# A change to a kernel

A Trainium2 kernel in raw Bass. Each change is traced through the code before it is run; then its result is given, and at the end why.

## The inputs

From the reference program:

~~~python
D_MODEL = 1024
BATCH = 1
SEQ = 2048
DEPTH = 1
DEC_BATCH = 8
DEC_SEQ = 4
PAST_LEN = 16384
PAGE_SIZE = 128
MIX_W = D_MODEL
H_GLA = 4
DV_GLA = MIX_W // 2 // H_GLA
DK_GLA = DV_GLA // 2
GLA_RANK = 16
GLA_TAU = 16.0
H_GDN = 4
DK_GDN = MIX_W // 2 // H_GDN
DV_GDN = DK_GDN
GDN_CONV_W = 4
D_FF = ((8 * D_MODEL // 3) + 127) // 128 * 128
FFN_CONV_W = 3
CHUNK = 32
EPS = 1e-6
GLA_QK = H_GLA * DK_GLA
GLA_V = H_GLA * DV_GLA
GDN_QK = H_GDN * DK_GDN
GDN_V = H_GDN * DV_GDN
GDN_CONV_C = 2 * GDN_QK + GDN_V
IN_SIZES = [GLA_QK, GLA_QK, GLA_V, GLA_V, GLA_RANK, GDN_CONV_C, GDN_V, H_GDN, H_GDN]
N_IN = sum(IN_SIZES)
IN_IDX = list(np.cumsum(IN_SIZES)[:-1].tolist())
kernel_name = "hymba_gla_gdn_convffn_step"
_drawn_inputs = setup_inputs
def setup_inputs(seed: int = 0) -> dict:
    key = jax.random.key(seed)
    ks = jax.random.split(key, 24)
    nrm = jax.random.normal
    f32 = jnp.float32
    dt_min, dt_max = 0.001, 0.1
    dt0 = jnp.exp(jax.random.uniform(ks[13], (DEPTH, H_GDN), f32) * (np.log(dt_max) - np.log(dt_min)) + np.log(dt_min))
    return {
        "x_prompt": nrm(ks[0], (BATCH, SEQ, D_MODEL), f32),
        "x_sample": nrm(ks[1], (DEC_BATCH, DEC_SEQ, D_MODEL), f32),
        "state_gla": 0.3 * nrm(ks[2], (DEPTH, DEC_BATCH, H_GLA, DK_GLA, DV_GLA), f32),
        "state_gdn": 0.1 * nrm(ks[3], (DEPTH, DEC_BATCH, H_GDN, DK_GDN, DV_GDN), f32),
        "state_gdn_conv": nrm(ks[4], (DEPTH, DEC_BATCH, GDN_CONV_W - 1, GDN_CONV_C), f32),
        "state_ffn_conv": nrm(ks[5], (DEPTH, DEC_BATCH, FFN_CONV_W - 1, 2 * D_FF), f32),
        "norm1_g": 1.0 + 0.02 * nrm(ks[6], (DEPTH, D_MODEL), f32),
        "w_in": nrm(ks[7], (DEPTH, D_MODEL, N_IN), f32) * D_MODEL ** -0.5,
        "gla_w_a2": nrm(ks[8], (DEPTH, GLA_RANK, GLA_QK), f32) * GLA_RANK ** -0.5,
        "gla_b_a": 0.1 * nrm(ks[9], (DEPTH, GLA_QK), f32),
        "gla_norm_g": 1.0 + 0.02 * nrm(ks[10], (DEPTH, DV_GLA), f32),
        "gdn_conv_w": nrm(ks[11], (DEPTH, GDN_CONV_W, GDN_CONV_C), f32) * GDN_CONV_W ** -0.5,
        "gdn_a_log": jnp.log(jax.random.uniform(ks[12], (DEPTH, H_GDN), f32, 1.0, 16.0)),
        "gdn_dt_bias": dt0 + jnp.log(-jnp.expm1(-dt0)),
        "gdn_norm_g": 1.0 + 0.02 * nrm(ks[14], (DEPTH, DV_GDN), f32),
        "w_out": nrm(ks[15], (DEPTH, MIX_W, D_MODEL), f32) * MIX_W ** -0.5,
        "norm2_g": 1.0 + 0.02 * nrm(ks[16], (DEPTH, D_MODEL), f32),
        "w_up": nrm(ks[17], (DEPTH, D_MODEL, 2 * D_FF), f32) * D_MODEL ** -0.5,
        "ffn_conv_w": nrm(ks[18], (DEPTH, FFN_CONV_W, 2 * D_FF), f32) * FFN_CONV_W ** -0.5,
        "w_down": nrm(ks[19], (DEPTH, D_FF, D_MODEL), f32) * D_FF ** -0.5,
        "norm_f_g": 1.0 + 0.02 * nrm(ks[20], (D_MODEL,), f32),
    }
def setup_inputs(seed=0):
    import zlib
    import numpy as np
    out = dict(_drawn_inputs(seed))
    spreads = {}
    factors = {'gla_norm_g': 6.229, 'gdn_norm_g': 7.196, 'norm2_g': 2.864, 'norm_f_g': 2.95}
    for name, (base, spread) in spreads.items():
        noise = np.random.default_rng([zlib.crc32(name.encode()), seed]).standard_normal(out[name].shape)
        drawn = base * np.exp(spread * noise) if base else spread * noise
        out[name] = __import__('jax').numpy.asarray(drawn.astype(out[name].dtype))
    for name, factor in factors.items():
        out[name] = (out[name] * factor).astype(out[name].dtype)
    return out
~~~

## The kernel

This version passes the check below. Parts that the changes do not touch are left out, as marked.

~~~python
# ... lines 1 to 6 stand in the diff
I32 = mybir.dt.int32
ALU = mybir.AluOpType
ACT = mybir.ActivationFunctionType
AX_X = mybir.AxisListType.X
D = 1024
T = 2048
NB, TS = 8, 4
S = NB * TS
# ... lines 15 to 17 left out
H = 4
# ... lines 19 to 25 left out
GW = NIN // GROUPS
O_QA, O_VA, O_GA, O_LOW, O_QKV, O_Z, O_BETA, O_DEC = 0, 512, 1024, 1536, 1552, 3088, 3600, 3604
EPS = 1e-6
ABS_BITS = 0x7FFFFFFF
SPANS = [64, 32, 16, 8, 4, 2, 1]
NL = len(SPANS)
SAMPLE_LEVELS = [NL - 2, NL - 1]
# ... lines 33 to 39 stand in the diff
UB = 5
UW = ALL // UB
YT = TILES + 1
A_MQ_GLA, A_MK_GDN, A_TAPS, A_WU, A_X = 9216, 10240, 10752, 11588, 14080
# ... lines 44 to 51 left out
def mixers(nc, arena, s_states_out, x_prompt, x_sample, x_t, state_gla, state_gdn, state_conv, norm1_g, w_in, w_a2, b_a,
           gla_g, conv_w, a_log, dt_bias, gdn_g, w_out, norm2_g, resid, hn_t,
           gla_p, gdn_p, conv_p, gla_s, gdn_s, conv_s, w_up, ffn_taps):
    with ExitStack() as ctx:
        def sb(name, shape, dt=F32):
            return ctx.enter_context(nc.sbuf_tensor(name, shape, dt))
        bank = [ctx.enter_context(nc.psum_tensor(f"mixer_bank{i}", [C, 512], F32)) for i in range(8)]
        w = arena[:, :].rearrange("p (k n) -> p k n", k=KT)
        ident = sb("ident", [C, C])
        ones = sb("ones", [C, C])
        level = sb("level", [C, NL, C])
# ... lines 63 to 93 left out
        qka = sb("qka", [C, 4, C])
# ... lines 95 to 98 left out
        ke = ex
        qe = sb("qe", [C, NL, 2, C])
# ... lines 101 to 104 left out
        at = sb("at", [C, 2, 2, C])
# ... lines 106 to 125 left out
        xi, xit = (shared(qe_, i) for i in range(2))
        pp = (shared(qe_, 2), shared(ex_, 2))
# ... lines 128 to 153 left out
        def sem(name):
            taken.append(ctx.enter_context(nc.semaphore(name)))
            return taken[-1]
# ... lines 157 to 199 left out
        s_qe_made = sem("qe_made")
        s_at_done = sem("at_done")
        s_at_level = sem("at_level")
# ... lines 203 to 229 left out
        s_qk_done = sem("qk_done")
        s_ab_made = sem("ab_made")
        s_ltm_made = sem("ltm_made")
        s_pp_cleared = sem("pp_cleared")
# ... lines 234 to 239 stand in the diff
        s_og_done = sem("og_done")
        s_sg_done = sem("sg_done")
        s_sg_new = sem("sg_new")
        s_wt_done = sem("wt_done")
# ... lines 244 to 283 left out
        s_held = sem("held")
        block = ctx.enter_context(nc.Block())
        def heads(b):
            return bank[b][:, :].rearrange("p (h i) -> p h i", h=H)
        def ring(g):
            return 1 if g == 0 else g % 2
        def blocks(v, l, r):
            span = SPANS[l]
            if len(v.shape) == 2:
                return v.rearrange("p (b r i) -> p b r i", r=2, i=span)[:, :, r, :]
            return v.rearrange("p g (b r i) -> p g b r i", r=2, i=span)[:, :, :, r, :]
# ... lines 295 to 300 stand in the diff
        def _(sp):
            x_columns = x_t.rearrange("(k p) n -> p k n", p=C)
            sp.dma_start(xc[:, :, :], x_columns[:, :, 0:C]).then_inc(s_xc_loaded, 16)
            sp.dma_start(xt[:, :], x_prompt[0:C, :]).then_inc(s_x_loaded, 16)
            def w_group(g):
                cols = slice(g * GW, (g + 1) * GW)
                sp.dma_start(w[:, :, cols], w_in.rearrange("(k p) n -> p k n", p=C)[:, :, cols])\
# ... lines 308 to 319 left out
            for p in range(3):
                cols = slice(p * 512, p * 512 + 512)
                sp.dma_start(taps[p][0:4, :], conv_w[:, cols]).then_inc(s_taps_loaded, 16)
                sp.dma_start(taps[p][4:28, :], state_conv[:, cols]).then_inc(s_taps_loaded, 16)
# ... lines 324 to 329 left out
            def wo_chunks(j, last):
                for i in range(4, last):
                    sp.wait_ge(s_wo_used, 16 * j + i - 3)
                    wo_chunk(j, i)
            def out_stores(t, rows, columns, n, reload):
# ... lines 335 to 339 left out
                sp.sem_inc(s_held, 1)
# ... lines 341 to 353 left out
            with sp.Fori(1, TILES - 2) as t:
                before = sp.snap(t - 1)
# ... lines 356 to 359 left out
                sp.sem_inc(s_held, 1)
# ... lines 361 to 401 left out
            for g in range(2):
                for half, part, slot in X_PARTS:
                    c0 = 2 * N0 * g + N0 * part
# ... lines 405 to 429 left out
        def _(gp):
            gp.memset(ident[:, :], 0.0).then_inc(s_ident_made, 1)
# ... lines 432 to 444 left out
            for l, span in enumerate(SPANS):
                v = level[:, l, :].rearrange("p (b r i) -> p b r i", r=2, i=span)[:, :, 1, :]
# ... lines 447 to 449 left out
            def within(v, pattern, row, length, low):
                steps = pattern if low else [[-p, n] for p, n in pattern]
                return gp.affine_select(out=v, in_=v, compare_op=ALU.is_ge, fill=0.0,
                                        base=0 if low else length - 1, pattern=steps,
                                        channel_multiplier=row if low else -row)
            for low in (True, False):
# ... lines 456 to 458 left out
                for l, span in enumerate(SPANS):
                    v = level[:, l, :].rearrange("p (b r i) -> p b r i", r=2, i=span)[:, :, 1, :]
                    x = within(v, [[-2 * span, C // (2 * span)], [0, span]], 1, span, low)
# ... lines 462 to 464 left out
            gp.tensor_tensor(incl_s[:, :], ident[0:S, 0:S], level[0:S, la_, 0:S], ALU.add)\
# ... lines 466 to 471 left out
            def mixer(t, n, sample, out):
                N = S if sample else C
                levels = SAMPLE_LEVELS if sample else range(NL)
# ... lines 475 to 477 left out
                gp.sem_inc(s_held, 1)
# ... lines 479 to 484 left out
                gp.tensor_tensor(ug[0:N, :, 0:N], m[0:N, 0:N].unsqueeze(1).to_broadcast([N, H, N]),
                                 gg[0:N, :].unsqueeze(2).to_broadcast([N, H, N]), ALU.mult)\
                    .then_inc(s_ug_made, 1)
                inv = list(reversed(levels))
                base = NL * t
                for a, l in enumerate(inv):
                    gp.wait_ge(s_lt_made, n)
                    gp.wait_ge(s_p_done, base + a)
# ... lines 493 to 502 stand in the diff
            gp.wait_ge(s_proj_done, GROUPS * (TILES + 1))
            gp.memset(hs_gla[:, :, :, :], 0.0).then_inc(s_hs_cleared, 1)
            mixer(TILES, TILES + 1, True, True)
# ... lines 506 to 516 left out
        def _(pe):
            def project(m, part, N):
# ... lines 519 to 521 left out
                if quarter == 0:
                    if g in (1, 3):
                        pe.wait_ge(s_proj_out, GROUPS * (m - 1) + g - g // 2)
                    elif g == 2 and (not isinstance(m, int) or m >= 3):
                        pe.wait_ge(s_out_out, 2 * m - 4)
                    elif g >= 4:
# ... lines 528 to 530 left out
                for k in range(quarter * KT // 4, (quarter + 1) * KT // 4):
                    x = pe.matmul(bank[ring(g)][0:N, 0:GW], hnt[:, k, 0:N], w[:, k, g * GW:(g + 1) * GW],
# ... lines 533 to 535 left out
            def project_out(t, part, N, banks_free):
# ... lines 537 to 542 left out
                for k in range(quarter * KT // 4, (quarter + 1) * KT // 4):
                    i = 8 * e + k
                    pe.wait_ge(s_wo_loaded[i % 4], 64 * (t - 1) + 16 * (i // 4 + 1))
                    pe.matmul(bank[0][0:N, :], mixt[k // H][:, k % H, 0:N], wo[i % 4][:, :],
# ... lines 547 to 553 left out
            def turn_heads(t, N):
# ... lines 555 to 557 left out
                for g in range(4):
                    x = pe.transpose(heads(2)[:, g, 0:N], proj[0:N, g * C:(g + 1) * C], ident[0:N, 0:N])
# ... lines 560 to 562 left out
                pe.transpose(bank[6][0:RANK, 0:N], proj[0:N, O_LOW:O_LOW + RANK], ident[0:N, 0:N])\
                    .then_inc(s_turned, 1)
            def mixer(t, n, sample, fill, turn_y, following):
                N = S if sample else C
                levels = list(SAMPLE_LEVELS if sample else range(NL))
# ... lines 568 to 570 left out
                for p in range(3):
                    if p == 2:
                        pe.wait_ge(s_mix_out, 2 * t)
                    for g in range(4):
                        c0 = O_QKV + (4 * p + g) * C
                        x = pe.transpose(heads(3 + p)[:, g, 0:N], proj[0:N, c0:c0 + C], ident[0:N, 0:N])
# ... lines 577 to 582 left out
                fill(0, 2)
                pe.wait_ge(s_g_made, n)
                pe.matmul(bank[6][0:N, 128:128 + H], (incl_s if sample else incl)[0:N, 0:N], gg[0:N, :],
                          start=True, stop=True)
                pe.matmul(bank[6][0:N, 132:132 + H], (seq_s if sample else ones)[0:N, 0:N], gg[0:N, :],
                          start=True, stop=True).then_inc(s_gcum_done, 1)
                fill(2, 4)
# ... lines 590 to 595 left out
                else:
                    x = pe.matmul(bank[2][:, :], ones[:, :], ug[:, :, :].rearrange("p h i -> p (h i)"),
                                  start=True, stop=True)
                x.then_inc(s_grow_done, 1)
                fill(4, 9)
                half = (len(levels) + 1) // 2
                pe.wait_ge(s_qe_made, 2 * t + 1)
# ... lines 603 to 625 stand in the diff
                        for h in range(H):
                            x = pe.matmul(heads(3 + p)[:, h, 0:N], ones[:, :], th_s[:, 4 * p + h, :],
                                          start=True, stop=True)
                    else:
                        x = pe.matmul(bank[3 + p][:, :], ones[:, :],
# ... lines 631 to 633 left out
                fill(18, 20)
                pe.wait_ge(s_gcol_out, n)
                for g in range(2):
                    x = pe.transpose(bank[6][0:N, 256 + g * C:256 + (g + 1) * C], kl[:, g, 0:N], ident[:, :])
                x.then_inc(s_kl_turned, 1)
                pe.wait_ge(s_norm_ln, n)
                for h in range(H):
                    x = pe.transpose(heads(4)[0:N, h, :], cv[:, 8 + h, 0:N], ident[:, :])
                x.then_inc(s_v_turned, 1)
                def gla_out():
                    pe.wait_ge(s_va_copied, n)
                    pe.wait_ge(s_at_level, (NL + 1) * t + len(levels) + 1)
# ... lines 646 to 651 left out
                    for h in range(H):
                        pe.matmul(heads(6)[0:N, h, :], at[0:N, h % 2, h // 2, 0:N], va[0:N, h, :],
# ... lines 654 to 664 left out
                fill(20, 21)
                pe.wait_ge(s_qk_normed, n)
                for h in range(H):
                    x = pe.transpose(heads(3)[0:N, h, :], cv[:, 4 + h, 0:N], ident[:, :])
# ... lines 669 to 677 left out
                fill(21, 22)
# ... lines 679 to 690 left out
                def turn_mixed(g):
# ... lines 692 to 694 left out
                    for h in range(H):
                        x = pe.transpose(heads(7 - 2 * g)[:, h, 0:N], osq[g][0:N, h, :], ident[0:N, 0:N])
                    x.then_inc(s_mix_turned, 1)
                for a, l in enumerate(reversed(levels)):
                    new = pp[a % 2]
                    if a == 5:
                        turn_mixed(0)
                    pe.wait_ge(s_ltm_made, NL * t + a + 1)
                    pe.wait_ge(s_xi_new, (NL - 1) * t + a)
                    for h in range(H):
                        if a:
                            x = pe.matmul(packed(heads(5)[0:N, h, 0:N // 2], l), ltm[0:N, h, 0:N],
                                          blocks(xi[0:N, h, 0:N], l, 0), start=True, stop=True)
# ... lines 708 to 726 stand in the diff
                            x = pe.transpose(heads(4)[0:N, h, 0:N], new[0:N, h, 0:N], ident[0:N, 0:N])
                    x.then_inc(s_dx_done, 1)
                    fill(22 + 2 * a if a == 1 and not sample else 23 + 2 * a, 24 + 2 * a)
                if sample:
                    turn_mixed(0)
                inv_done = NL * t + len(levels)
                pe.wait_ge(s_xit_new, inv_done)
                for h in range(H):
                    x = pe.matmul(heads(5)[:, h, 0:N], kb[0:N, h, :], xit[0:N, h, 0:N], start=True, stop=True)
                x.then_inc(s_wt_done, 1)
                fill(36, 37)
# ... lines 738 to 744 left out
                for h in range(H):
                    pe.matmul(heads(2)[0:N, h, :], xit[0:N, h, 0:N], vb[0:N, h, :], start=True, stop=False)
# ... lines 747 to 754 left out
                fill(37, 38)
                pe.wait_ge(s_xi_new, (NL - 1) * t + len(levels) - 1)
# ... lines 757 to 823 left out
            def fills(t, m, banks_free):
                def fill(i, j):
                    for part in range(i, j):
                        if part < 16 and part % 2 == 0:
                            if t is not None:
                                project_out(t, part // 2, C, banks_free)
                        elif m is not None:
                            project(m, part // 2 if part < 16 else part - 8, C)
# ... lines 832 to 857 left out
        def _(act):
# ... lines 859 to 892 left out
            def mixer(t, n, sample, out, fill, front):
                N = S if sample else C
                levels = list(SAMPLE_LEVELS if sample else range(NL))
                act.wait_ge(s_turned, 5 * t + 2)
                act.wait_ge(s_a_done, t)
                act.copy(lowt[:, 0:N], bank[6][0:RANK, 0:N]).then_inc(s_low_out, 1)
# ... lines 899 to 924 left out
                act.wait_ge(s_at_done, ROUNDS * t)
                act.wait_ge(s_qe_made, 2 * t)
                act.mul(qka[:, 0:2, 0:N], heads(2)[:, 0:2, 0:N], DKA ** -0.5)
                act.copy(qka[:, 2:4, 0:N], heads(2)[:, 2:4, 0:N]).then_inc(s_qka_out, 1)
# ... lines 929 to 984 left out
                act.copy(ked[0:N, :], bank[6][0:N, 256:512]).then_inc(s_ked_out, 1)
# ... lines 986 to 1048 left out
            def fills(n, m):
                def fill(g):
                    if g == 0:
                        act.wait_ge(s_turned, 5 * n)
                    if g == 1:
                        act.wait_ge(s_va_copied, n)
                    if g == 2:
                        act.wait_ge(s_gates_silu, 2 * n)
                    if g == 7:
                        act.wait_ge(s_d_rel, n)
                        act.wait_ge(s_gates_tanh, 3 * n)
                    evacuate(m, g, C)
# ... lines 1061 to 1077 left out
        def _(dve):
            def front_out(m, N):
                dve.wait_ge(s_xc_loaded, 16 * m)
                dve.wait_ge(s_proj_done, GROUPS * (m - 1))
                dve.tensor_tensor(hnt[:, :, 0:N], xc[:, :, 0:N], g1[:, :].unsqueeze(2).to_broadcast([C, KT, N]),
                                  ALU.mult).then_inc(s_hn_out, 1)
            def evacuate_out(t, e, N):
# ... lines 1085 to 1088 left out
                dve.sem_inc(s_held, 1)
                cols = slice(e * 512, e * 512 + 512)
                dve.tensor_tensor(yo[0:N, cols], bank[0][0:N, :], xr[0:N, cols], ALU.add).then_inc(s_out_out, 1)
            def keep_y(t, N):
                dve.wait_ge(s_y_turned, t)
                dve.wait_ge(s_resid_stored, 16 * t)
                for b in range(2):
                    x = dve.tensor_tensor(hs[:, 4 * b:4 * b + 4, 0:N], heads(b)[:, :, 0:N],
                                          g2[:, 4 * b:4 * b + 4].unsqueeze(2).to_broadcast([C, 4, N]), ALU.mult)
                x.then_inc(s_hs_made, 1)
            def mixer(t, n, sample, out, front):
                N = S if sample else C
                levels = list(SAMPLE_LEVELS if sample else range(NL))
# ... lines 1102 to 1104 left out
                dve.sem_inc(s_held, 1)
                dve.tensor_tensor(drel[0:N, :], proj[0:N, O_DEC:O_DEC + H], dtb[0:N, :], ALU.add)\
                    .then_inc(s_d_rel, 1)
                dve.wait_ge(s_d_rel, n)
                dve.tensor_scalar(dabs[0:N, :].bitcast(I32), drel[0:N, :].bitcast(I32), ABS_BITS, None,
# ... lines 1110 to 1128 stand in the diff
                        dve.wait_ge(s_tap, 4 * t + tap)
                    for c in range(CT):
                        if sample:
                            src = cx[:, c, 0:NB * 7].rearrange("p (b i) -> p b i", b=NB)[:, :, tap:tap + TS]
# ... lines 1133 to 1169 left out
                for l in levels + [E_LAST]:
                    span = SPANS[l] if l < NL else (TS if sample else C)
                    width = 2 * span if l < NL else span
                    b = bcum[:, :, 0:N].rearrange("p g (b i) -> p g b i", i=width)
                    dve.tensor_tensor(ex[:, l, :, 0:N].rearrange("p g (b i) -> p g b i", i=width), b,
                                      b[:, :, :, span - 1:span].to_broadcast([C, 2, N // width, width]),
# ... lines 1176 to 1178 left out
                if sample:
                    for l in levels + [E_LAST, E_ZERO]:
# ... lines 1181 to 1190 left out
                dve.wait_ge(s_p_out, NL * t)
# ... lines 1192 to 1196 left out
                dve.tensor_copy(gcol[0:N, :], bank[6][0:N, 128:132])
                dve.tensor_copy(gend[0:N, :], bank[6][0:N, 132:136]).then_inc(s_gcol_out, 1)
# ... lines 1199 to 1203 left out
                half = (len(levels) + 1) // 2
                for some in (levels[:half], levels[half:]):
                    for l in some:
                        dve.tensor_tensor(blocks(qe[:, l, :, 0:N], l, 1), blocks(qka[:, 0:2, 0:N], l, 1),
                                          blocks(ex[:, l, :, 0:N], l, 1), ALU.mult)
                        x = dve.tensor_tensor(blocks(ke[:, l, :, 0:N], l, 0), blocks(qka[:, 2:4, 0:N], l, 0),
                                              blocks(ex[:, l, :, 0:N], l, 0), ALU.mult)
                    if l == levels[-1]:
                        dve.tensor_tensor(q0[:, :, 0:N], qka[:, 0:2, 0:N], ex[:, E_ZERO, :, 0:N], ALU.mult)
                        x = dve.tensor_tensor(kl[:, :, 0:N], qka[:, 2:4, 0:N], ex[:, E_LAST, :, 0:N], ALU.mult)
                    x.then_inc(s_qe_made, 1)
                for g, c0 in enumerate((O_GA, O_Z)):
                    dve.wait_ge(s_gates_tanh, 3 * t + g + 1)
                    dve.scalar_tensor_tensor(out=gate[0:N, g, :, :].rearrange("p h v -> p (h v)"),
                                             in0=gate[0:N, g, :, :].rearrange("p h v -> p (h v)"), scalar=1.0,
# ... lines 1219 to 1232 stand in the diff
                dve.wait_ge(s_conv_tanh, n)
                for p in range(3):
                    x = dve.scalar_tensor_tensor(out=cv[:, 4 * p:4 * p + 4, 0:N],
                                                 in0=tq[:, 4 * p:4 * p + 4, 0:N], scalar=1.0,
# ... lines 1237 to 1253 left out
                dve.tensor_tensor(dti[0:N, :, 0:N], dtt[0:N, :, 0:N],
                                  m_.unsqueeze(1).to_broadcast([N, H, N]), ALU.mult)\
                    .then_inc(s_dti_made, 1)
                if sample:
                    dve.memset(at[0:S, :, :, 0:S], 0.0).then_inc(s_at_cleared, 1)
                    dve.wait_ge(s_at_cleared, 2)
                if sample:
                    turn_levels(0, len(levels))
                    evacuate_out(t, 1, C)
                turn_levels(len(levels) if sample else 6, NL + 1)
# ... lines 1264 to 1271 left out
                dve.tensor_tensor(kb[0:N, :, :], heads(3)[0:N, :, :],
                                  begcol[0:N, :].unsqueeze(2).to_broadcast([N, H, DV]), ALU.mult)\
# ... lines 1274 to 1276 left out
                dve.tensor_tensor(kh[0:N, :, :], heads(3)[0:N, :, :],
                                  gdec[0:N, :].unsqueeze(2).to_broadcast([N, H, DV]), ALU.mult)\
# ... lines 1279 to 1285 left out
                dve.wait_ge(s_ltm_made, NL * t)
# ... lines 1287 to 1295 left out
                if sample:
                    dve.wait_ge(s_qg_made, n)
                    for g in range(2):
                        dve.tensor_tensor(mq_gla[:, g, :, :], cols_s[:, :, :],
                                          q0[:, g, 0:S].unsqueeze(1).to_broadcast([C, NB, S]), ALU.mult)
                    for h in range(H):
                        x = dve.tensor_tensor(mq_gdn[:, h, :, :], cols_s[:, :, :],
                                              cv[:, h, 0:S].unsqueeze(1).to_broadcast([C, NB, S]), ALU.mult)
                    x.then_inc(s_masked_qk, 1)
                    keep_y(t, C)
                def keep_gla():
                    dve.wait_ge(s_sg_done, n)
                    for h in range(H):
                        r = slice(64 * (h % 2), 64 * (h % 2) + 64)
# ... lines 1310 to 1325 left out
                unit = ident[0:N, 0:N].unsqueeze(1).to_broadcast([N, H, N])
                for a, l in enumerate(reversed(levels)):
                    last = a == len(levels) - 1
                    some = [N, H, N // (2 * SPANS[l]), SPANS[l]]
                    new = pp[a % 2][0:N, :, 0:N]
                    extra = NL - len(levels) if last else 0
                    if a == 0 and sample:
                        sum_squares()
                    dve.wait_ge(s_p_done, NL * t + a + 1)
                    dve.wait_ge(s_dx_done, NL * t + a)
                    product = packed(heads(5)[0:N, :, 0:N // 2], l) if a else blocks(heads(5)[0:N, :, 0:N], l, 0)
                    dve.tensor_tensor(blocks(new, l, 0), product,
                                      nbeta[0:N, :].unsqueeze(2).unsqueeze(3).to_broadcast(some), ALU.mult)\
# ... lines 1339 to 1345 stand in the diff
                            keep_gla()
# ... lines 1347 to 1352 stand in the diff
                        dve.wait_ge(s_xit_new, NL * t + a)
                    if 0 < a and not last:
# ... lines 1355 to 1365 stand in the diff
                        gate_out(0)
                if sample:
                    dve.wait_ge(s_wt_out, n)
                    for h in range(H):
                        x = dve.tensor_tensor(mw_gdn[:, h, :, :], cols_s[:, :, :],
                                              wt[:, h, 0:S].unsqueeze(1).to_broadcast([C, NB, S]), ALU.mult)
                    x.then_inc(s_masked_w, 1)
                if sample:
# ... lines 1374 to 1376 left out
                    for h in range(H):
                        eb = ex[:, E_ZERO, h // 2, 0:S].rearrange("p (b i) -> p b i", b=NB)[:, :, TS - 1:TS]
                        x = dve.tensor_tensor(hs_gla[:, h, :, :], hs_gla[:, h, :, :],
                                              eb.to_broadcast([C, NB, DV]), ALU.mult)
                    x.then_inc(s_sg_scaled, 1)
                    dve.wait_ge(s_sg_scaled, 1)
                def add_gla(first, last):
                    for pos in range(first, last):
                        h, q = divmod(pos, 2)
                        r = slice(64 * (h % 2), 64 * (h % 2) + 64)
# ... lines 1387 to 1389 left out
                def add_gdn(first, last):
                    for pos in range(first, last):
# ... lines 1392 to 1399 left out
                if not sample:
                    dve.wait_ge(s_od_done, n)
                    dve.tensor_tensor(hgdn[:, :, :], hgdn[:, :, :],
                                      egrow[:, :, C - 1:C].to_broadcast([C, H, DV]), ALU.mult)\
# ... lines 1404 to 1412 left out
                if sample:
                    add_gla(2, 8)
                    dve.wait_ge(s_od_done, n)
                    for h in range(H):
                        eb = egrow[:, h, 0:S].rearrange("p (b i) -> p b i", b=NB)[:, :, TS - 1:TS]
                        x = dve.tensor_tensor(hs_gdn[:, h, :, :], hs_gdn[:, h, :, :],
                                              eb.to_broadcast([C, NB, DV]), ALU.mult)
# ... lines 1420 to 1426 left out
            for v, x in ((one, 1.0), (eps, EPS), (eps4, 4 * EPS), (lnq, -0.5 * math.log(DV))):
                x = dve.memset(v[:, :], x)
            x.then_inc(s_hs_stored, 16)
            dve.memset(ones[:, :], 1.0)
# ... lines 1431 to 1436 stand in the diff
                front_out(m, C)
            dve.wait_ge(s_masks_made, 6)
            mixer(0, 1, False, False, lambda: front_out(3, C))
# ... lines 1440 to 1451 left out
def mlp(nc, arena, s_states_out, w_up, w_down, norm_f_g, resid, hn_t, y_p, y_s, ffn_p, ffn_s):
    with ExitStack() as ctx:
        def sb(name, shape, dt=F32):
            return ctx.enter_context(nc.sbuf_tensor(name, shape, dt))
# ... lines 1456 to 1465 left out
        bank = [ctx.enter_context(nc.psum_tensor(f"mlp_bank{i}", [C, 512], F32)) for i in range(8)]
        run_bank, p_bank, q_bank = bank[0:2], bank[2], bank[3]
# ... lines 1468 to 1475 left out
        ident = sb("ident_mlp", [C, C])
# ... lines 1477 to 1493 left out
        def sem(name):
            return ctx.enter_context(nc.semaphore(name))
# ... lines 1496 to 1521 left out
        s_m1, s_m2, s_m3, s_m4, s_m5, s_m6, s_m7 = (sem(f"product{i}") for i in range(1, 8))
# ... lines 1523 to 1571 left out
        def _(sp):
            def x_blocks(ps):
# ... lines 1574 to 1576 left out
                for g in range(G):
                    for half, part, slot in X_PARTS:
                        c0 = t0 + 2 * N * g + N * part
                        sp.dma_start(xb[:, slot, :, g * N:(g + 1) * N],
                                     src[:, half * HK:(half + 1) * HK, c0:c0 + N]).then_inc(s_x_in[g], 16)
# ... lines 1582 to 1592 left out
            def start(ps):
# ... lines 1594 to 1596 left out
                for b in range(4):
                    rows = slice(ps * T // 2 + b // 2 * 512, ps * T // 2 + b // 2 * 512 + 512)
                    cols = slice(b % 2 * 512, b % 2 * 512 + 512)
# ... lines 1600 to 1655 left out
        def _(pe):
            def product(out, left, slot, ps, g, first):
# ... lines 1658 to 1663 left out
            def m1(ps, f, p, g):
# ... lines 1665 to 1669 left out
                product(run_bank[(p * ps + g) % 2], wu[p][:, 0, 0:HK, :], B11, ps, g, True).then_inc(s_m1, 1)
            def up(ps, f, p, fill):
# ... lines 1672 to 1675 left out
                for g in range(G):
# ... lines 1677 to 1682 left out
                    product(p_bank, a12, B21, ps, g, True).then_inc(s_m2, 1)
# ... lines 1684 to 1690 left out
                    product(run, ws[p][:, S2, :, :], T2, ps, g, False).then_inc(s_m6, 1)
                    if not (fixed(f, 1) and ps == 0 and g == 0):
                        pe.wait_ge(s_q2_added, J)
                    product(q_bank, ws[p][:, S1, :, :], T1, ps, g, True).then_inc(s_m5, 1)
                    pe.wait_ge(s_u2_out, J + 1)
                    product(run, ws[p][:, S3, :, :], T3, ps, g, False).then_inc(s_m7, 1)
# ... lines 1697 to 1701 left out
                    product(run, a22, T4, ps, g, False).then_inc(s_m4, 1)
                    pe.wait_ge(s_q1_added, J + 1)
                    product(q_bank, ws[p][:, S4, :, :], B22, ps, g, False).then_inc(s_m3, 1)
# ... lines 1705 to 1712 left out
            def down(ps, i, p, half, first, last):
# ... lines 1714 to 1719 left out
                for o in range(14 * half + first, 14 * half + min(last, 14)):
# ... lines 1721 to 1727 left out
                    pe.matmul(bank[4 + o % 4][:, :], left, right, start=True, stop=True).then_inc(s_down_done, 1)
# ... lines 1729 to 1785 left out
        def _(act):
            def m1_out(ps, f, p, g):
                N = PASSES[ps][2]
                c0 = 2 + 2 * N * g
# ... lines 1790 to 1794 left out
                act.copy(raw[p][0][:, c0:c0 + N], run_bank[(p * ps + g) % 2][:, 0:N]).then_inc(s_m1_out, 1)
            def first_taps(ps, f, p, g):
                _, G, N, _, _ = PASSES[ps]
                J = group(ps, f, g)
                c0 = 2 * N * g
# ... lines 1800 to 1824 left out
            def up(ps, f, p):
                _, G, N, _, _ = PASSES[ps]
                for g in range(G):
                    J = group(ps, f, g)
                    run = run_bank[(p * ps + g) % 2]
                    c0 = 2 + 2 * N * g
# ... lines 1831 to 1835 left out
                    act.copy(raw[p][0][:, c0 + N:c0 + 2 * N], run[:, 0:N]).then_inc(s_u2_out, 1)
                    act.wait_ge(s_m7, J + 1)
                    act.copy(raw[p][1][:, c0 + N:c0 + 2 * N], run[:, 0:N]).then_inc(s_u3_out, 1)
# ... lines 1839 to 1841 left out
                    act.copy(raw[p][1][:, c0:c0 + N], run[:, 0:N]).then_inc(s_c21_out, 1)
# ... lines 1843 to 1884 left out
        def _(gp):
# ... lines 1886 to 1905 left out
            def taps(ps, f, p):
# ... lines 1907 to 1910 left out
                gp.sem_inc(s_gp_held_mlp, 1)
# ... lines 1912 to 1914 left out
                gp.sem_inc(s_gp_held_mlp, 1)
# ... lines 1916 to 1920 left out
            def keep(ps, f, p):
# ... lines 1922 to 1925 left out
                gp.sem_inc(s_gp_held_mlp, 1)
# ... lines 1927 to 1936 left out
                gp.sem_inc(s_gp_held_mlp, 1)
# ... lines 1938 to 1963 left out
            gp.memset(ident[:, :], 0.0).then_inc(s_ident_made, 1)
# ... lines 1965 to 1985 left out
        def _(dve):
            def add(ps, f, p, g, between=(), behind=()):
                N = PASSES[ps][2]
                J = group(ps, f, g)
                c0 = 2 + 2 * N * g
# ... lines 1991 to 2032 left out
            def conv(ps, f, p, g, a, i):
                _, G, N, _, _ = PASSES[ps]
                J = group(ps, f, g)
                c0 = 2 * N * g
# ... lines 2037 to 2079 left out
            def down(ps, i, half):
                n = first_out(ps, i)
                for o in range(14 * half, OUTS[ps] if half else 14):
# ... lines 2083 to 2087 left out
                    dve.tensor_tensor(v, v, bank[4 + o % 4][:, :], ALU.add).then_inc(s_y_added, 1)
# ... lines 2089 to 2115 left out
            def close(ps):
                n, o = first_out(ps, PAIRS - 1), 0
                order = ORDER + (8,) * ps
                for k, t in enumerate(order):
# ... lines 2120 to 2122 left out
                    for e in range(2):
# ... lines 2124 to 2127 left out
                        if t == 8:
                            dve.tensor_copy(v, bank[4 + o % 4][0:N, :]).then_inc(s_y_added, 1)
                        else:
                            dve.tensor_tensor(v, v, bank[4 + o % 4][0:N, :], ALU.add).then_inc(s_y_added, 1)
# ... lines 2132 to 2144 left out
            def pair(ps, i, p):
                act_part, (first, second) = (partial(act_parts, ps, i - 1, 1 - p),), weight_parts(ps, i - 1)
                last = up(ps, i, p, 0, (((), act_part), (first, second)))
# ... lines 2148 to 2152 left out
                last = up(ps, i, p, 1, combine_parts(ps) if closing else ())
# ... lines 2154 to 2221 left out
~~~

## The check

Each version is built for the chip and then run in the instruction-level simulator with its race detector on. The run must end, and the outputs must be finite and agree with the reference within bounds. A version can fail by a data race, a semaphore race, a deadlock, NaN or inf, wrong values, a read of memory that it has not written, or a refusal by the build. The simulator fills memory that was never written with NaN and refuses most reads of bytes that still belong to an earlier tile. The race detector takes semaphore waits and drains, with what follows from them, as order. Queue order serves between TensorE's matmuls and transposes, except in the row-tile case below; on another engine it does not order a compute instruction's write after an earlier compute instruction's read, whatever the distance. It also counts as data races, when nothing orders them, two engines on one PSUM bank and 32-partition quadrant, reads included; two matmuls from different row tiles of one tiling mode into one bank and quadrant; and two Pool instructions in which different Q7 cores both read or both write the same 16 partitions, the cores being counted from each operand's start partition. A wait on an engine's compute instruction covers its earlier compute instructions. Most reads of SBUF or PSUM bytes last written under another tensor's name are refused, padding included.

## Change 1, to the kernel above

~~~diff
--- before.py
+++ after.py
@@ -1,6 +1,7 @@
 import math
 from contextlib import ExitStack
 from functools import partial
+from itertools import product as every
 import concourse.bass as bass
 from concourse import mybir
 F32 = mybir.dt.float32
@@ -33,7 +34,8 @@
 E_LAST, E_ZERO = NL, NL + 1
 LN_AND_EXP = "natural_log_exp_and_others"
 NE = NL + 2
-ROUNDS = (NL + 1) // 2
+ROUND = 3
+ROUNDS = (NL + ROUND) // ROUND
 DFF = 2816
 FT = DFF // C
 ALL = T + S
@@ -234,6 +236,7 @@
         s_p_done = sem("p_done")
         s_p_out = sem("p_out")
         s_dx_done = sem("dx_done")
+        s_xi_turned = sem("xi_turned")
         s_xi_new = sem("xi_new")
         s_xit_new = sem("xit_new")
         s_qg_made = sem("qg_made")
@@ -295,6 +298,19 @@
         def packed(v, l):
             names = "p (b i) -> p b i" if len(v.shape) == 2 else "p g (b i) -> p g b i"
             return v.rearrange(names, i=SPANS[l])
+        def level_out(a, l, e, N):
+            n = N // 2 if l < NL else N
+            c0 = 128 * (a % ROUND) if l < NL else 256
+            return bank[5 + 2 * e][0:N, c0:c0 + 2 * (64 if l < NL else 128)]\
+                .rearrange("p (g i) -> p g i", g=2)[:, :, 0:n]
+        def strips(l, N):
+            if l == NL:
+                return [(slice(k, k + S), slice(k, k + S), slice(k, k + S)) for k in range(0, N, S)]
+            span = SPANS[l]
+            if span < S:
+                return [(slice(k, k + S), slice(k, k + S), slice(k // 2, k // 2 + S // 2)) for k in range(0, N, S)]
+            return [(slice(k + i, k + i + S), slice(k + span, k + 2 * span), slice(k // 2, k // 2 + span))
+                    for k in range(0, N, 2 * span) for i in range(0, span, S)]
         def halves(b):
             return bank[b][:, 0:2 * C].rearrange("p (g i) -> p g i", g=2)
         @block.sync
@@ -493,10 +509,11 @@
                     gp.tensor_tensor(ltm[0:N, :, 0:N], lt[0:N, :, 0:N],
                                      level[0:N, l, 0:N].unsqueeze(1).to_broadcast([N, H, N]), ALU.mult)\
                         .then_inc(s_ltm_made, 1)
-                    if a >= 2:
-                        gp.wait_ge(s_dx_done, base + a - 1)
-                        gp.sem_inc(s_held, 1)
-                    gp.memset(blocks(pp[a % 2][0:N, :, 0:N], l, 1), 0.0).then_inc(s_pp_cleared, 1)
+                    if a in (0, len(inv) - 1):
+                        if a >= 2:
+                            gp.wait_ge(s_dx_done, base + a - 1)
+                            gp.sem_inc(s_held, 1)
+                        gp.memset(blocks(pp[a % 2][0:N, :, 0:N], l, 1), 0.0).then_inc(s_pp_cleared, 1)
             mixer(0, 1, False, False)
             with gp.Fori(1, TILES) as t:
                 mixer(t, gp.snap(t + 1), False, True)
@@ -603,23 +620,26 @@
                 pe.wait_ge(s_a_abs, n)
                 pe.wait_ge(s_a_min, n)
                 for a, l in enumerate(levels + [NL]):
-                    if a // 2 * 2 <= half < a // 2 * 2 + 2 and a % 2 == 0 or a == half == 1:
-                        pe.wait_ge(s_qe_made, 2 * n)
-                    if a >= 2 and a % 2 == 0:
-                        fill(*((9, 16) if sample else ((9, 11), (11, 13), (13, 16))[a // 2 - 1]))
-                        pe.wait_ge(s_at_level, (NL + 1) * t + a)
-                    for h in range(H):
-                        p0 = 64 * (h % 2)
-                        out = heads(5 + 2 * (h % 2))[0:N, 2 * (a % 2) + h // 2, :]
-                        if l < NL:
-                            x = pe.matmul(packed(out[:, 0:N // 2], l), ke[p0:p0 + 64, l, h // 2, 0:N],
-                                          blocks(qe[p0:p0 + 64, l, h // 2, 0:N], l, 1), start=True, stop=True)
+                    if a % ROUND == 0:
+                        if a:
+                            fill(*((9, 12), (12, 16))[a // ROUND - 1])
+                            pe.wait_ge(s_at_level, (NL + 1) * t + a)
+                        if a <= half < a + ROUND:
+                            pe.wait_ge(s_qe_made, 2 * n)
+                        pe.sem_inc(s_held, 1)
+                    for g, (keys, queries, cols), e in every(range(2), strips(l, N), range(2)):
+                        out = level_out(a, l, e, N)[keys, g, cols]
+                        r = slice(64 * e, 64 * e + 64)
+                        if l == NL:
+                            x = pe.matmul(out, qka[r, 2 + g, keys], qka[r, g, queries], start=True, stop=True)
+                        elif SPANS[l] < S:
+                            x = pe.matmul(packed(out, l), ke[r, l, g, keys], blocks(qe[r, l, g, queries], l, 1),
+                                          start=True, stop=True)
                         else:
-                            x = pe.matmul(out[:, 0:N], qka[p0:p0 + 64, 2 + h // 2, 0:N],
-                                          qka[p0:p0 + 64, h // 2, 0:N], start=True, stop=True)
-                    if a % 2 or l == NL:
+                            x = pe.matmul(out, ke[r, l, g, keys], qe[r, l, g, queries], start=True, stop=True)
+                    if a % ROUND == ROUND - 1 or l == NL:
                         x.then_inc(s_at_done, 1)
-                fill(16, 18)
+                fill(9 if sample else 16, 18)
                 pe.wait_ge(s_conv_sq, n)
                 for p in range(2):
                     if sample:
@@ -708,19 +728,24 @@
                         else:
                             x = pe.transpose(heads(5)[0:N, h, 0:N], ltm[0:N, h, 0:N], ident[0:N, 0:N])
                     x.then_inc(s_p_done, 1)
+                    if a >= 2:
+                        for h in range(H):
+                            x = pe.transpose(heads(4)[0:N, h, 0:N], xi[0:N, h, 0:N], ident[0:N, 0:N])
+                        x.then_inc(s_xi_turned, 1)
                     if a == 1 and not sample:
                         turn_y()
                     else:
                         fill(22 + 2 * a, 23 + 2 * a)
+                    last = a == len(levels) - 1
                     pe.wait_ge(s_p_out, NL * t + a + 1)
-                    pe.wait_ge(s_pp_cleared, NL * t + a + 1)
+                    if a == 0 or last:
+                        pe.wait_ge(s_pp_cleared, 2 * t + last + 1)
                     pe.wait_ge(s_xit_new, NL * t + a)
-                    if 0 < a < len(levels) - 1:
-                        for h in range(H):
-                            pe.matmul(packed(heads(3)[0:N, h, 0:N // 2], l), xit[0:N, h, 0:N],
-                                      blocks(new[0:N, h, 0:N], l, 0), start=True, stop=True)
                     for h in range(H):
-                        if a:
+                        if 0 < a and not last:
+                            x = pe.matmul(packed(heads(3)[0:N, h, 0:N // 2], l), xit[0:N, h, 0:N],
+                                          blocks(new[0:N, h, 0:N], l, 0), start=True, stop=True)
+                        elif a:
                             x = pe.matmul(packed(heads(4)[0:N, h, 0:N // 2], l), new[0:N, h, 0:N],
                                           blocks(xit[0:N, h, 0:N], l, 1), start=True, stop=True)
                         else:
@@ -1110,19 +1135,19 @@
                                   ALU.bitwise_and).then_inc(s_d_abs, 1)
                 def turn_levels(first, last):
                     for a, l in list(enumerate(levels + [NL]))[first:last]:
-                        dve.wait_ge(s_at_done, ROUNDS * t + a // 2 + 1)
+                        dve.wait_ge(s_at_done, ROUNDS * t + a // ROUND + 1)
                         dve.wait_ge(s_at_level, (NL + 1) * t + a)
                         dve.sem_inc(s_held, 1)
                         for e in range(2):
-                            out, new = at[0:N, e, :, 0:N], heads(5 + 2 * e)[0:N, 2 * (a % 2):2 * (a % 2) + 2, :]
+                            out, new = at[0:N, e, :, 0:N], level_out(a, l, e, N)
                             if l < NL:
                                 msk = blocks(level[0:N, l, 0:N].bitcast(I32), l, 1).unsqueeze(1)
                                 x = dve.copy_predicated(blocks(out, l, 1),
                                                         msk.to_broadcast([N, 2, N // (2 * SPANS[l]), SPANS[l]]),
-                                                        packed(new[:, :, 0:N // 2], l))
+                                                        packed(new, l))
                             else:
                                 msk = ident[0:N, 0:N].bitcast(I32).unsqueeze(1)
-                                x = dve.copy_predicated(out, msk.to_broadcast([N, 2, N]), new[:, :, 0:N])
+                                x = dve.copy_predicated(out, msk.to_broadcast([N, 2, N]), new)
                         x.then_inc(s_at_level, 1)
                 def conv_tap(tap):
                     if tap:
@@ -1219,14 +1244,13 @@
                                              in1=proj[0:N, c0:c0 + H * DV], op0=ALU.add, op1=ALU.mult)\
                         .then_inc(s_gates_silu, 1)
                 if not sample:
-                    turn_levels(0, 2)
+                    turn_levels(0, ROUND)
                 conv_tap(2)
                 if not sample:
-                    turn_levels(2, 4)
+                    turn_levels(ROUND, 2 * ROUND)
                 conv_tap(3)
                 if not sample:
                     dve.tensor_copy(cx[:, :, 0:3], cx[:, :, C:C + 3]).then_inc(s_halo_kept, 1)
-                    turn_levels(4, 6)
                 if out and not sample:
                     evacuate_out(t, 1, C)
                 tq = th_s if sample else th
@@ -1339,7 +1363,7 @@
                         .then_inc(s_p_out, 1 + extra)
                     if a == 0:
                         dve.wait_ge(s_p_out, NL * t + 1)
-                        dve.wait_ge(s_pp_cleared, NL * t + 1)
+                        dve.wait_ge(s_pp_cleared, 2 * t + 1)
                         dve.tensor_tensor(xi[0:N, :, 0:N], unit, new, ALU.add)\
                             .then_inc(s_xi_new, 1)
                         if not sample:
@@ -1347,6 +1371,11 @@
                             sum_squares()
                     if a == 1 and out and not sample:
                         keep_y(t, C)
+                    if a >= 2:
+                        dve.wait_ge(s_xi_turned, (NL - 2) * t + a - 1)
+                        before = levels[len(levels) - a]
+                        dve.tensor_copy(blocks(xit[0:N, :, 0:N], before, 1), blocks(heads(4)[0:N, :, 0:N], before, 1))\
+                            .then_inc(s_xit_new, 1)
                     dve.wait_ge(s_dx_done, NL * t + a + 1)
                     if a:
                         dve.wait_ge(s_xi_new, (NL - 1) * t + a)
@@ -1355,11 +1384,11 @@
                         v = blocks(xi[0:N, :, 0:N], l, 0)
                         dve.tensor_tensor(v, v, packed(heads(3)[0:N, :, 0:N // 2], l), ALU.add)\
                             .then_inc(s_xi_new, 1)
-                    if a:
+                    if a and last:
                         v = blocks(xit[0:N, :, 0:N], l, 1)
                         dve.tensor_tensor(v, v, packed(heads(4)[0:N, :, 0:N // 2], l), ALU.add)\
                             .then_inc(s_xit_new, 1)
-                    else:
+                    elif a == 0:
                         dve.tensor_tensor(xit[0:N, :, 0:N], unit, heads(4)[0:N, :, 0:N], ALU.add)\
                             .then_inc(s_xit_new, 1)
                     if a == min(3, len(levels) - 1):
@@ -1431,6 +1460,8 @@
             dve.memset(hgla[:, :, :], 0.0)
             dve.memset(hgdn[:, :, :], 0.0)
             dve.memset(cx[:, :, 0:3], 0.0).then_inc(s_halo_kept, 1)
+            for b in (5, 7):
+                dve.memset(bank[b][:, :], 0.0)
             dve.memset(at[:, :, :], 0.0).then_inc(s_at_cleared, 1)
             dve.wait_ge(s_g1_loaded, 16)
             for m in (1, 2):
~~~

### Trace

1. The hunks in order.
- Import: `product as every`. No memory touched.
- Constants: `ROUND = 3`, and `ROUNDS` goes from (7+1)//2 = 4 to (7+3)//3 = 3.
- New semaphore `s_xi_turned`.
- Helpers `level_out` (banks 5 and 7) and `strips`.
- Pool: the `pp` memset runs only at the first and last inversion level; `s_pp_cleared` changes to match.
- PE levels: three levels per round, each matmul cut into 32-key strips. Fills and waits move.
- PE inversion: `xi` is transposed into bank 4 for a >= 2, and at middle levels the product with `new` goes only to bank 3.
- DVE `turn_levels`: new `s_at_done` counts and new views; call ranges (0,3), (3,6), (6,8).
- DVE inversion: `xit` is refreshed by a copy from bank 4.
- DVE start: memset of banks 5 and 7.

2. Round counts. A prompt tile has a = 0..7, where a = 7 is `NL`. `a % ROUND == ROUND - 1 or l == NL` increments at a = 2, 5 and 7, which is 3 = `ROUNDS`. DVE waits 3t+1 for a = 0..2, 3t+2 for 3..5, and 3t+3 for 6 and 7. The sample has a = 0, 1 and 2; a = 2 meets both conditions but is one increment, giving 3·16+1, and DVE waits 49 for all three. ScalarE's `act.wait_ge(s_at_done, ROUNDS * t)` still means that the previous tile's last round is done.

3. Columns. For l < NL, `c0 = 128 * (a % 3)` with two groups of 64 gives 0..127, 128..255 and 256..383. `NL` takes 256..511, beside a = 6 at 0..127. In the sample, a = 0 and 1 take 0..255 and `NL` takes 256..511. No overlap inside a round, and each output stays in one 2 KiB bank.

4. Do the strips cover what the mask selects?
- Span 64: k = 0, keys 0..31 and 32..63, queries 64..127, cols 0..63.
- Span 32: k = 0 and 64, queries 32..63 and 96..127, cols 0..31 and 32..63.
- Span 16 and less: keys and queries k..k+31, high halves packed into cols k/2..k/2+15; a pair of blocks has at most 32 rows, so it stays in its strip.
- `NL`: diagonal 32×32 blocks, and the mask is `ident`.

Every selected element is written. Head h = 2g+e keeps rows 64e and group g, which matches `at[..., e, g]`.

5. Unwritten rows. At span 64, keys 64..127 are not computed, yet `copy_predicated` reads `packed(new, l)` over all N partitions. Could that be NaN? Banks 5 and 7 are cleared whole by `dve.memset(bank[b][:, :], 0.0)` under the same tensor names, and later contents are earlier results in them. The mask drops those rows. The memset is fp32 into PSUM, legal for VectorE.

6. Is the memset ordered before PE's use? It precedes `front_out(1, C)` on DVE, and `hnt` is needed for the first projection. A wait on `s_hn_out` covers it. PE's start-up lines are left out, so an early transpose into bank 5 or 7 cannot be excluded by print; nothing printed shows one.

7. Row tiles. K = 64 at row 0 goes to bank 5, and at row 64 to bank 7, for each `e`. No bank receives both row tiles inside a round. Output starts at 0, 32, 64 or 96 with M = 32 are the column tile positions that the Trainium skill's TensorE page allows. Each matmul is a complete group with `start=True`, so clearing a neighbour's bits loses nothing.

8. Is `qe` ready? `half` = 4 on prompt tiles. Round 0 reads levels 0..2, inside the first half 0..3. At a = 3, `a <= half < a + ROUND` is 3 <= 4 < 6, so the wait for 2n comes before levels 4 and 5. In the sample half = 1 and it fires at a = 0. DVE makes both halves before any `turn_levels`, so no cycle.

9. Reuse of banks 5 and 7. At a = 3 PE waits `s_at_level` 8t+3 and at a = 6 8t+6; DVE has then read the previous round. The sample's removed wait guarded no reuse, because all three levels have separate columns and DVE reads only after 49. `gla_out` still waits for len(levels)+1 levels.

10. Fills and deadlock. Prompt: (9,12), (12,16), then (16,18): none skipped. Sample: `fill(9, 18)`. DVE's `turn_levels(3, 6)` now depends on part 11, which is `project(m, 5)`, group 1 quarter 1; the bank wait sits under `quarter == 0`, in part 9, already there before. DVE's `evacuate_out(t, 1, C)` needs part 14. On a prompt tile this lies in (12,16), issued before the 8t+6 wait, which `turn_levels(3, 6)` has already been able to meet. In the sample PE reaches part 14 without waiting for the level copies. Closed.

11. `pp` clearing. Pool increments twice per tile, at a = 0 and a = 6 (a = 1 in the sample). PE waits 2t+1 and 2t+2; DVE waits 2t+1. Middle levels read only `blocks(new, l, 0)`, freshly written by DVE. The whole of `new` is read at a = 0 and last, where the high blocks are cleared. The last prompt memset on `pp[0]` waits dx_done base+5, after a = 4's reader. DVE writes the other half, cols 0..63, against 64..127.

12. Bank 4. At a = 2 PE overwrites what DVE read at a = 0; PE met `s_xit_new` 7t+1 during a = 1. At a = 3 the a = 2 copy is covered by 7t+2, awaited during a = 2. At a = 6 PE transposes, DVE copies, PE waits 7t+6, then writes the product into bank 4. Between them PE writes nothing else into bank 4.

13. Counts. `s_xit_new`: one at a = 0, none at a = 1, copies at 2..6 (five), and the final add: 7 = NL. `s_xi_turned`: 5 = NL-2 per tile; DVE waits 5t+a-1, so 5t+1 at a = 2 and 5t+5 at a = 6. The sample has a = 0 and the final add, matching `inv_done` = 7t+2, and never transposes `xi`.

14. Values. `before = levels[len(levels) - a]` at a = 2 is levels[5], the level of a = 1. That update changed only high rows of `xi`, so only high columns of its transpose changed; the copy replaces exactly `blocks(..., before, 1)`. PE's transpose waited `s_xi_new` 6t+a, hence the update is in it. The product at level a then uses the refreshed `xit`.

15. Same-engine hazards on DVE. The VectorE page says DRAIN does not make read-after-write safe. The final add reads `xit` after the a = 6 copy, and `dve.wait_ge(s_xit_new, NL * t + a)` with 7t+6 covers that. Copy at a = 3 after copy at a = 2 is covered by 7t+2. PE's read of `xit` at a-1 ends before `s_dx_done` 7t+a, which DVE awaited. DVE updates `xi` after `s_dx_done` 7t+a+1, so PE's transpose has finished.

16. `pe.sem_inc(s_held, 1)` adds another incrementer; no printed wait uses `s_held`. The name `every` leaves the local `product` uses alone.

17. Weighing. Counts, columns, coverage and reuse all close. The riskiest new access is the transpose into bank 4 ahead of the `s_p_out` wait; it closes by `pe.wait_ge(s_xit_new, NL * t + a)` of the level before. What remains is the start-up use of banks 5 and 7 in omitted lines. The forecast is a pass.

Verdict before the run: it passes the check (chance of passing: 82 in 100).

### Result

The version passed the check. It also gave the right result on a Trainium2 chip.

## Why change 1 passed

A near version read memory that it had not written, or went out of bounds:

~~~text
RuntimeError: Attempt to read data for psum tensor mixer_bank7 (id: 8) accessed memory that's partially uninitialized
~~~

From that version to this one:

~~~diff
--- before.py
+++ after.py
@@ -1461,4 +1461,6 @@
             dve.memset(hgdn[:, :, :], 0.0)
             dve.memset(cx[:, :, 0:3], 0.0).then_inc(s_halo_kept, 1)
+            for b in (5, 7):
+                dve.memset(bank[b][:, :], 0.0)
             dve.memset(at[:, :, :], 0.0).then_inc(s_at_cleared, 1)
             dve.wait_ge(s_g1_loaded, 16)
~~~

The weak point is the read of scores that the strips no longer compute. At span 64, `strips` gives keys 0..31 and 32..63 only, so rows 64..127 of that level's view are not written. At span 32 the keys are 0..31 and 64..95, so rows 32..63 and 96..127 are not written either, and at every span below 64 each computed row strip gets only its own columns. `turn_levels` still gives `packed(new, l)` over all N partitions to `copy_predicated`. The mask decides what is stored in `at`, not what is read.

`dve.memset(bank[b][:, :], 0.0)` for banks 5 and 7 gives those bytes a value under their own tensor names before any level is read. Later tiles find zeros or older results there, and the mask drops them.

The near version lacks only that memset, and its message names `mixer_bank7` as partially uninitialized. The message names no instruction; a level copy with `e` = 1 is the likely reader. Bank 5 likely escaped because the tile's own transposes into `heads(3 + p)` with p = 2 fill all four of its heads before the levels. Nothing printed fills bank 7 before them.

The deciding rule, that a masked read of never-written PSUM is refused, comes from the message and the stated check. Before the change every level's matmul wrote all N rows and all N/2 packed columns, so no such gap existed.

The trace in hindsight. Step 5 decided it: it asked what `copy_predicated` reads where the strips compute nothing, and found the answer in the memset of banks 5 and 7. It did not list rows 32..63 and 96..127 at span 32, nor the cross-strip columns left unwritten at the spans below 64, which the same line covers.

Step 9 is false where it says "The sample's removed wait guarded no reuse". In the old layout a = 2 used `2 * (a % 2)` = 0, the slots of a = 0, so the wait did guard reuse; the new columns, together with the single round after which alone DVE reads (49), make it needless.

Step 17 ranks the bank 4 transpose riskiest, while the near run shows the read of bank 7 breaking first.

Step 6 rested on left-out PE start-up lines. The pass settles that doubt for the simulator: no race with the memset was reported. The chip run shows a right result only.

To carry over. When matmuls are cut down to the blocks a mask keeps, while a predicated copy still reads the whole PSUM view, check who first writes every skipped row and column. Check each bank separately, since another use may fill one and not its twin.
